# A change to a kernel

A Trainium2 kernel in raw Bass. Each change is traced through the code before it is run; then its result is given, and at the end why.

## The inputs

From the reference program:

~~~python
D_MODEL = 1024
BATCH = 1
SEQ = 256
DEPTH = 2
CHUNK = 64
Q_BLOCK = 128
D_MIX = D_MODEL
D_FF = 2816
CONV_K = 4
EPS = 1e-6
ROPE_THETA = 10000.0
GDN_HEADS = 4
GDN_DK = 64
GDN_DV = 64
GDN_QK_W = GDN_HEADS * GDN_DK
GDN_W = GDN_HEADS * GDN_DV
DIFF_HEADS = 4
DIFF_DH = 32
DIFF_DV = 2 * DIFF_DH
DIFF_QK_W = 2 * DIFF_HEADS * DIFF_DH
DIFF_W = DIFF_HEADS * DIFF_DV
SSD_HEADS = 4
SSD_P = 64
SSD_N = 128
SSD_G = 2
SSD_W = SSD_HEADS * SSD_P
MLSTM_HEADS = 4
MLSTM_DH = 64
MLSTM_W = MLSTM_HEADS * MLSTM_DH
IN_SPLITS = (GDN_QK_W, GDN_QK_W, GDN_W, GDN_W, GDN_HEADS, GDN_HEADS,
             DIFF_QK_W, DIFF_QK_W, DIFF_W,
             SSD_W, SSD_W + 2 * SSD_G * SSD_N, SSD_HEADS,
             MLSTM_W, MLSTM_W, MLSTM_W, MLSTM_W, MLSTM_HEADS, MLSTM_HEADS)
IN_COLS = sum(IN_SPLITS)
_first_inputs = first_inputs
_narrow_inputs = first_inputs
HEAD_DIM = 64
RET_HEADS = 4
RET_DK = 64
RET_DV = 128
DIL_HEADS = 4
SB_HEADS = 4
IN_WIDTH = sum(IN_SIZES)
BLOCK = 128
def setup_inputs(seed=0):
    out = dict(first_inputs(seed))
    for name, value in second_inputs(seed + 1).items():
        if name != "x":
            out[name + "_2"] = value
    return out
def setup_inputs(seed=0):
    import zlib
    import numpy as np
    out = dict(_drawn_inputs(seed))
    spreads = {}
    factors = {'b_ada_2': 2.992}
    for name, (base, spread) in spreads.items():
        noise = np.random.default_rng([zlib.crc32(name.encode()), seed]).standard_normal(out[name].shape)
        drawn = base * np.exp(spread * noise) if base else spread * noise
        out[name] = jnp.asarray(drawn.astype(out[name].dtype))
    for name, factor in factors.items():
        out[name] = (out[name] * factor).astype(out[name].dtype)
    return out
~~~

## The kernel

This version passes the check below. Parts that the changes do not touch are left out, as marked.

~~~python
from contextlib import ExitStack
import numpy as np
import concourse.bass as bass
from concourse import mybir
F32 = mybir.dt.float32
F32R = mybir.dt.float32r
BF16 = mybir.dt.bfloat16
ALU = mybir.AluOpType
ACT = mybir.ActivationFunctionType
AX = mybir.AxisListType.X
P = 128
SEQ = 256
TILES = SEQ // P
D = 1024
KT = D // P
# ... lines 16 to 56 left out
NR = R_GAIN + D
F_CONV, F_CB = 0, 48
NFP = 54
ARENA = 23376
class Steps:
    def __init__(self, sem, names):
        self.sem, self.names, self.turn = sem, names.split(), 0
        assert len(set(self.names)) == len(self.names)
    def at(self, name, use):
        return use * len(self.names) + (self.names.index(name) + 1)
    def done(self, name):
        assert self.names[self.turn] == name, (self.names[self.turn], name)
        self.turn = (self.turn + 1) % len(self.names)
        return self.sem
def over(ap, shape, *dims):
    for d in dims:
        ap = ap.unsqueeze(d)
    return ap.to_broadcast(shape)
def build(nc, t, out):
    ctx = ExitStack()
    def sb(name, shape, dt=F32):
        return ctx.enter_context(nc.sbuf_tensor(name, shape, dt))
    def sem(name):
        return ctx.enter_context(nc.semaphore(name))
    def steps(name, names):
        return Steps(sem(name), names)
    ps = ctx.enter_context(nc.psum_tensor("ps", [P, 8, 512], F32))
    x = sb("x", [P, TILES, D])
    tok = sb("tok", [P, TILES, D])
    hT = sb("hT", [P, 2, KT, SEQ], F32R)
    hT_hi, hT_lo = hT[:, 0, :, :], hT[:, 1, :, :]
    raw = sb("raw", [P, SLOTS, KT * FB])
    w_hi = sb("w_hi", [P, UBUF, UNIT], F32R)
    w_lo = sb("w_lo", [P, UBUF, UNIT], F32R)
    hidden = sb("hidden", [P, 2, 2 * SEQ])
    silu_g, act = hidden[:, 0, :], hidden[:, 1, :]
    act_hi = sb("act_hi", [P, FB // P, SEQ], F32R)
    act_lo = sb("act_lo", [P, FB // P, SEQ], F32R)
    rows = sb("rows", [P, 2, D])
    arena = sb("arena", [P, ARENA])
    base = sb("base", [P, NBASE])
    stat = sb("stat", [P, 8])
    bn = sb("bn", [P, TILES, 2, 6])
    mv = sb("mv", [P, TILES, 2])
    IDENT, TRIU = base[:, C_IDENT:C_IDENT + P], base[:, C_TRIU:C_TRIU + P]
    ONES, SU = base[:, C_ONES:C_ONES + P], base[:, C_SU:C_SU + P]
    TU = base[:, C_TRIU:C_TRIU + SEQ]
    x_ready = sem("x_ready")
    base_in = sem("base_in")
    settled = sem("settled")
    rows_in = sem("rows_in")
    raw_in = [sem(f"raw_in{i}") for i in range(SLOTS)]
    unit_hi, unit_lo = sem("unit_hi"), sem("unit_lo")
    unit_done = sem("unit_done")
    silu_done, act_ready = sem("silu_done"), sem("act_ready")
    gate_part, gate_sum = sem("gate_part"), sem("gate_sum")
    up_part, up_sum = sem("up_part"), sem("up_sum")
    act_split, act_rest = sem("act_split"), sem("act_rest")
    proj_evac = sem("proj_evac")
    pre_t = steps("pre_t", "trans0 trans1a trans1b")
    pre_a, pre_ra = steps("pre_a", "hi0 hi1a hi1b"), steps("pre_ra", "ssq0 root0 ssq1 root1")
    pre_v, pre_rv = steps("pre_v", "tok0 tok1 lo0 lo1a lo1b"), steps("pre_rv", "rstd0 rstd1")
    acc_half = sem("acc_half")
    post_a = steps("post_a", "table ssq0 root0 ssq1 root1")
    post_v = steps("post_v", "gained0 rstd0 gained1 rstd1")
    pre2_v = steps("pre2_v", "scaled")
    bn_done, ln_r = sem("bn_done"), sem("ln_r")
    mod_a = steps("mod_a", "shift scale rows")
    ln_v = steps("ln_v", "gated mixed stats var centred")
    ln_a = steps("ln_a", "root")
    def settle(eng):
        eng.sem_inc(settled, 1)
    def acc(tile):
        return ps[:, 2 * tile:2 * tile + 2, :]
    def home(B, j):
        return (B + (j[1] if isinstance(j, tuple) else j)) % UBUF
    def hi_unit(a, B, j, slot, loads, half, width=UNIT):
        buf = home(B, j)
        if half == 0:
            a.wait_ge(raw_in[slot], loads * 16)
        a.wait_ge(unit_done, B + (j - UBUF + 1 + CREDIT if not isinstance(j, tuple) else j[0] + (j[1] - UBUF + 1 + CREDIT)))
        nc.scalar.activation(w_hi[:, buf, 0:width], raw[:, slot, half * UNIT:half * UNIT + width],
                             ACT.Copy).then_inc(unit_hi, 1)
    def lo_unit(v, B, j, slot, half, width=UNIT):
        buf = home(B, j)
        v.wait_ge(unit_hi, B + (j + 1 if not isinstance(j, tuple) else j[0] + (j[1] + 1)))
        nc.vector.tensor_tensor(w_lo[:, buf, 0:width], raw[:, slot, half * UNIT:half * UNIT + width],
                                w_hi[:, buf, 0:width].bitcast(F32), ALU.subtract).then_inc(unit_lo, 1)
    def first_hi(a, B, loads):
        hi_unit(a, B, 0, 0, loads[0] + 1, 0)
    def first_lo(v, B):
        lo_unit(v, B, 0, 0, 0)
    def unit_ready(pe, which, B, j):
        n = 1 + (CREDIT if which is unit_lo else 0)
# ... lines 151 to 197 left out
    def token_unit(pe, B, j, bank, half, width=FB, chunks=4):
# ... lines 199 to 210 left out
            for k in range(chunks):
                last = nc.tensor.matmul(o, hT_hi[:, 4 * half + k, c], l_[:, k, :], start=False,
                                        stop=(end and tile == 1 and k == chunks - 1))
        last.then_inc(unit_done, 1)
    def row_pair(pe, B, j, left):
        for tile in range(TILES):
            c = slice(tile * P, (tile + 1) * P)
            for i in range(2):
                buf = home(B, j + i)
                unit_ready(pe, unit_hi, B, j + i)
                for part in left[i]:
                    for half in range(2):
                        nc.tensor.matmul(ps[:, 2 * tile + half, :], part[:, c], w_hi[:, buf, half * 512:(half + 1) * 512],
                                         start=False, stop=False)
                unit_ready(pe, unit_lo, B, j + i)
                for half in range(2):
                    last = nc.tensor.matmul(ps[:, 2 * tile + half, :], left[i][0][:, c],
                                            w_lo[:, buf, half * 512:(half + 1) * 512], start=False, stop=i == 1)
                if tile == 1:
                    last.then_inc(unit_done, 1)
            if tile == 0:
                last.then_inc(acc_half, 1)
    def row_unit(pe, B, j, left, start, stop):
        buf = home(B, j)
        unit_ready(pe, unit_hi, B, j)
        for tile in range(TILES):
            c = slice(tile * P, (tile + 1) * P)
            for i, part in enumerate(left):
                for half in range(2):
                    nc.tensor.matmul(ps[:, 2 * tile + half, :], part[:, c], w_hi[:, buf, half * 512:(half + 1) * 512],
                                     start=start and i == 0, stop=False)
        unit_ready(pe, unit_lo, B, j)
        for tile in range(TILES):
            c = slice(tile * P, (tile + 1) * P)
            for half in range(2):
                last = nc.tensor.matmul(ps[:, 2 * tile + half, :], left[0][:, c],
                                        w_lo[:, buf, half * 512:(half + 1) * 512], start=False, stop=stop)
        last.then_inc(unit_done, 1)
    def ffn_load(sp, l, slot, w, i):
        sp.dma_start(raw[:, slot, :], w[bass.ds(l, 1), i, :, :].rearrange("l i p n -> p (l i n)")).then_inc(
            raw_in[slot], 16)
# ... lines 252 to 257 stand in the diff
        ffn_load(sp, l, 0, wg, slice(1, 2))
        sp.wait_ge(unit_lo, B + (4 + CREDIT))
        ffn_load(sp, l, 1, wu, slice(1, 2))
        ffn_load(sp, l, 2, wd, slice(0, 1))
        extra()
        if between:
            between(first_chunk)
        for first, end in FFN_LOOPS[1:] if between else ((2, NF),):
            with sp.Fori(first, end) as i:
                sp.wait_ge(unit_lo, B + i * 6 + (CREDIT - 4))
                ffn_load(sp, l, 0, wg, bass.ds(i, 1))
                sp.wait_ge(unit_lo, B + i * 6 + (CREDIT - 2))
                ffn_load(sp, l, 1, wu, bass.ds(i, 1))
                ffn_load(sp, l, 2, wd, bass.ds(i - 1, 1))
                if between and first == 2:
                    between(i - 1)
        ffn_load(sp, l, 3, wd, slice(NF - 1, NF))
    def ffn_pe(pe, B, f, g):
        left = lambda kk: (act_hi[:, kk, :], act_lo[:, kk, :])
        def gate_up(n, j, entry=False):
            pe.wait_ge(silu_done, n + 1)
            if entry:
                entry_unit(pe, B, g)
                pre_done(pe, g)
            else:
                wide_unit(pe, B, j(0), 4, 0)
            wide_unit(pe, B, j(1), 4, 1)
            pe.wait_ge(act_ready, n + 1)
            wide_unit(pe, B, j(2), 6, 0)
            wide_unit(pe, B, j(3), 6, 1)
        gate_up(f * NF, lambda r: r, True)
        def full_round(i, start):
            gate_up(f * NF + i, lambda r: (i * 6, r - 2))
            pe.wait_ge(act_split, f * NF + i)
            pe.wait_ge(act_rest, f * NF + i + 1)
            row_unit(pe, B, (i * 6, 2), left(0), start, False)
            row_unit(pe, B, (i * 6, 3), left(1), False, False)
        full_round(1, True)
        with pe.Fori(2, NF) as i:
            full_round(i, False)
# ... lines 298 to 304 stand in the diff
            nc.scalar.activation(home[:, 0:FB // P, :].rearrange("p s t -> p (s t)"), act, ACT.Copy).then_inc(act_split, 1)
        def gate_copy(n, done):
            a.wait_ge(unit_done, done)
            a.wait_ge(up_sum, n + 1)
            nc.scalar.activation(part, ps[:, 4:6, SEQ:512], ACT.Copy).then_inc(gate_part, 1)
        def silu(n):
            a.wait_ge(gate_sum, n + 1)
            nc.scalar.activation(silu_g, silu_g, ACT.Silu).then_inc(silu_done, 1)
        def up_copy(n, done):
            a.wait_ge(unit_done, done)
# ... lines 315 to 320 stand in the diff
            for r in range(2):
                hi_unit(a, B, (i * 6, r - 2), 0, loads[0] + i + 1, r)
            up_copy(f * NF + i - 1, B + i * 6 + (CREDIT - 2))
            split_act(f * NF + i - 1, B + i * 6 + (CREDIT - 2))
            for r in range(2, 4):
                hi_unit(a, B, (i * 6, r - 2), 1, loads[1] + i + 1, r - 2)
            gate_copy(f * NF + i, B + i * 6 + CREDIT)
            hi_unit(a, B, (i * 6, 2), 2, loads[2] + i, 0)
            silu(f * NF + i)
            hi_unit(a, B, (i * 6, 3), 2, loads[2] + i, 1)
        up_copy(f * NF + (NF - 1), B + (NF * 6 - 4 + CREDIT))
        hi_unit(a, B, 6 * NF - 2, 3, loads[3] + 1, 0)
        split_act(f * NF + (NF - 1), B + (NF * 6 - 4 + CREDIT), hT_hi)
        hi_unit(a, B, 6 * NF - 1, 3, loads[3] + 1, 1)
    def ffn_dve(v, B, f, between=None):
        def rest_act(n, home=act_lo, hi=act_hi):
            v.wait_ge(act_split, n + 1)
            nc.vector.tensor_tensor(home[:, 0:FB // P, :].rearrange("p s t -> p (s t)"), act,
                                    hi[:, 0:FB // P, :].rearrange("p s t -> p (s t)").bitcast(F32),
                                    ALU.subtract).then_inc(act_rest, 1)
        def halves(z, bank):
            return z.rearrange("p (s t) -> p s t", s=2), ps[:, bank:bank + 2, 0:SEQ]
        def gate_add(n):
            v.wait_ge(act_ready, n + 1)
            v.wait_ge(gate_part, n + 1)
            out_, in_ = halves(silu_g, 4)
            nc.vector.tensor_tensor(out_, in_, part, ALU.add).then_inc(gate_sum, 1)
        def product(n):
            v.wait_ge(up_part, n + 1)
            v.wait_ge(act_rest, n + 1)
            out_, in_ = halves(act, 6)
            nc.vector.tensor_tensor(out_, in_, part, ALU.add).then_inc(up_sum, 1)
            v.wait_ge(silu_done, n + 2)
            v.wait_ge(up_sum, n + 2)
            nc.vector.tensor_tensor(act, silu_g, act, ALU.mult).then_inc(act_ready, 1)
        for r in range(1, 4):
            lo_unit(v, B, r, r // 2, r % 2)
        gate_add(f * NF)
        for first, end in FFN_LOOPS if between else ((1, NF),):
            with v.Fori(first, end) as i:
                for r in range(2):
                    lo_unit(v, B, (i * 6, r - 2), 0, r)
                product(f * NF + i - 1)
                rest_act(f * NF + i - 1)
                for r in range(2, 4):
                    lo_unit(v, B, (i * 6, r - 2), 1, r % 2)
                gate_add(f * NF + i)
                for r in range(4, 6):
                    lo_unit(v, B, (i * 6, r - 2), 2, r % 2)
                if between and first == 1:
                    between(first_chunk)
                if between and first == 2:
                    between(i - 1)
        product(f * NF + (NF - 1))
        lo_unit(v, B, 6 * NF - 2, 3, 0)
        rest_act(f * NF + (NF - 1), hT_lo, hT_hi)
        lo_unit(v, B, 6 * NF - 1, 3, 1)
    def ffn_end(B):
        return unit_done, B + (6 * NF + CREDIT)
    def transposes_pe(tile):
        for k in range(KT):
            c = (k % 2) * SEQ + tile * P
            last = nc.tensor.transpose(ps[:, 4 + k // 2, c:c + P], tok[:, tile, k * P:(k + 1) * P], IDENT)
        return last
    def hT_half(w, i):
        return w[:, 4 * i:4 * i + 4, :].rearrange("p (b k) t -> p b (k t)", b=2)
    def split_hi(a, i, A):
        nc.scalar.activation(hT_half(hT_hi, i), ps[:, 4 + 2 * i:6 + 2 * i, :], ACT.Copy).then_inc(A.done(f"hi{i}"), 1)
    def split_lo(v, i, A, use, V):
        v.wait_ge(A.sem, A.at(f"hi{i}", use))
        nc.vector.tensor_tensor(hT_half(hT_lo, i), ps[:, 4 + 2 * i:6 + 2 * i, :], hT_half(hT_hi, i).bitcast(F32),
                                ALU.subtract).then_inc(V.done(f"lo{i}"), 1)
    def pre_half_hi(pe, g):
        pe.wait_ge(pre_a.sem, pre_a.at("hi1a", g))
    def pre_half_lo(pe, g):
        pe.wait_ge(pre_v.sem, pre_v.at("lo1a", g))
    def pre_done(pe, g):
        pe.wait_ge(pre_v.sem, pre_v.at("lo1b", g))
    def tile_bank(tile):
        return acc(tile).rearrange("p b (k t) -> p b k t", k=4)
    def tile_of(w, tile):
        return w[:, :, tile * P:(tile + 1) * P].rearrange("p (b k) t -> p b k t", b=2)
    def pre_pe(pe, g):
        for tile in range(TILES):
            pe.wait_ge(pre_v.sem, pre_v.at(f"tok{tile}", g))
            for k in range(KT):
                last = nc.tensor.transpose(tile_bank(tile)[:, k // 4, k % 4, :], tok[:, tile, k * P:(k + 1) * P], IDENT)
                if tile == 0 and k == KT - 1:
                    last.then_inc(pre_t.done("trans0"), 1)
                if tile == 1 and k == KT // 2 - 1:
                    last.then_inc(pre_t.done("trans1a"), 1)
        last.then_inc(pre_t.done("trans1b"), 1)
    PIECES = (("0", 0, slice(0, 2)), ("1a", 1, slice(0, 1)), ("1b", 1, slice(1, 2)))
    def pre_hi(a, g):
        for name, tile, b in PIECES:
            a.wait_ge(pre_t.sem, pre_t.at(f"trans{name}", g))
            nc.scalar.activation(tile_of(hT_hi, tile)[:, b], tile_bank(tile)[:, b], ACT.Copy).then_inc(
                pre_a.done(f"hi{name}"), 1)
    def pre_lo(v, g):
        for name, tile, b in PIECES:
            v.wait_ge(pre_a.sem, pre_a.at(f"hi{name}", g))
# ... lines 422 to 428 stand in the diff
                                 accum_out=stat[:, 2 + tile:3 + tile]).then_inc(pre_ra.done(f"ssq{tile}"), 1)
# ... lines 430 to 435 stand in the diff
        for tile in range(TILES):
            v.wait_ge(x_ready, g * 16 + 8 * tile + 8)
            v.wait_ge(pre_ra.sem, pre_ra.at(f"root{tile}", g))
            nc.vector.reciprocal(stat[:, 2 + tile:3 + tile], stat[:, 2 + tile:3 + tile]).then_inc(pre_rv.done(f"rstd{tile}"), 1)
            v.wait_ge(pre_rv.sem, pre_rv.at(f"rstd{tile}", g))
            nc.vector.scalar_tensor_tensor(tok[:, tile, :], x[:, tile, :], stat[:, 2 + tile:3 + tile], rows[:, 1, :],
                                           ALU.mult, ALU.mult).then_inc(pre_v.done(f"tok{tile}"), 1)
        pre_lo(v, g)
    def pre2_act(a, g):
        a.wait_ge(x_ready, g * 16 + 16)
        pre_hi(a, g)
    def pre2_dve(v, g):
        shift, scale1 = mrow[:, 0, :], mrow[:, 1, :]
        v.wait_ge(x_ready, g * 16 + 16)
        v.wait_ge(mod_a.sem, mod_a.at("rows", g - 6))
        nc.vector.tensor_tensor(tok[:], x[:], over(scale1, [P, TILES, D], 1), ALU.mult).then_inc(pre2_v.done("scaled"), 1)
        v.wait_ge(pre2_v.sem, pre2_v.at("scaled", g - 6))
        for tile in range(TILES):
            nc.vector.tensor_tensor(tok[:, tile, :], tok[:, tile, :], shift, ALU.add).then_inc(
                pre_v.done(f"tok{tile}"), 1)
        pre_lo(v, g)
    def post_act(a, g, which, weight, ready):
        nc.scalar.activation(stat[:, 7:8], one[:], ACT.Sqrt).then_inc(post_a.done("table"), 1)
        for tile in range(TILES):
            if tile == 0:
                a.wait_ge(acc_half, g + 1)
            else:
                a.wait_ge(*ready)
            nc.scalar.activation(hidden[:], acc(tile), ACT.Square,
                                 accum_out=stat[:, tile:tile + 1]).then_inc(post_a.done(f"ssq{tile}"), 1)
            a.wait_ge(post_a.sem, post_a.at(f"ssq{tile}", g))
            nc.scalar.activation(stat[:, tile:tile + 1], stat[:, tile:tile + 1], ACT.Sqrt, scale=1.0 / (D * weight ** 2),
                                 bias=eps[:, which:which + 1]).then_inc(post_a.done(f"root{tile}"), 1)
    def post_dve(v, g):
        v.wait_ge(rows_in, g * 16 + 32)
        for tile in range(TILES):
            v.wait_ge(post_a.sem, post_a.at(f"ssq{tile}", g))
            nc.vector.tensor_tensor(tok[:, tile, :].rearrange("p (b n) -> p b n", b=2), acc(tile),
                                    rows[:, 0, :].rearrange("p (b n) -> p b n", b=2),
                                    ALU.mult).then_inc(post_v.done(f"gained{tile}"), 1)
            v.wait_ge(post_a.sem, post_a.at(f"root{tile}", g))
            nc.vector.reciprocal(stat[:, tile:tile + 1], stat[:, tile:tile + 1]).then_inc(post_v.done(f"rstd{tile}"), 1)
            v.wait_ge(post_v.sem, post_v.at(f"rstd{tile}", g))
            nc.vector.scalar_tensor_tensor(x[:, tile, :], tok[:, tile, :], stat[:, tile:tile + 1],
                                           x[:, tile, :], ALU.mult, ALU.add).then_inc(x_ready, 8)
    def ln_act(a, h):
        a.wait_ge(ln_v.sem, ln_v.at("var", h))
        nc.scalar.activation(stat[:, 2:4], stat[:, 0:2], ACT.Sqrt).then_inc(ln_a.done("root"), 1)
    def ln_dve(v, h, ready, gate):
# ... lines 485 to 514 left out
        last.then_inc(x_ready, 16)
    def mixer_load(sp, B, ends, n, src, width=KT * FB):
# ... lines 517 to 521 left out
    def mixer_hi(a, B, ends, n, loads):
        for j, half in mixer_units(ends, n):
            width = UNIT if ends[n] - (ends[n - 1] if n else 0) == 2 else KT * SMALL
            hi_unit(a, B, j, n % SLOTS, loads[n % SLOTS] + (n // SLOTS + 1), half, width)
# ... lines 526 to 543 left out
    def row_of(out, col):
        return nc.tensor.matmul(out, col.to_broadcast([P, P]), IDENT, start=True, stop=True)
    def prefix_row(bank, off, col0, col1):
        nc.tensor.matmul(ps[:, bank, off:off + SEQ], col0.to_broadcast([P, P]), TU, start=True, stop=False)
        return nc.tensor.matmul(ps[:, bank, off + P:off + SEQ], col1.to_broadcast([P, P]), TRIU, start=False, stop=True)
# ... lines 549 to 617 left out
    sq = dS.rearrange("p a b -> p (a b)")[:, 0:TILES * D].rearrange("p (a b) -> p a b", a=TILES)
# ... lines 619 to 885 left out
    def mixer1_act(a, B, loads, l):
# ... lines 887 to 893 left out
        def projection(n):
            mixer_hi(a, B, ENDS1, n + 1, loads)
# ... lines 896 to 906 left out
            else:
                func = ACT.Sigmoid if n == 13 else ACT.Silu if n > 13 else ACT.Copy
# ... lines 909 to 917 left out
        hi_unit(a, B, 1, 0, loads[0] + 1, 1)
# ... lines 919 to 921 left out
        nc.scalar.activation(cv[:, 0:4, :], cv[:, 0:4, :], ACT.Silu).then_inc(A1.done("silu_qk"), 1)
# ... lines 923 to 941 left out
        nc.scalar.activation(cv[:, 4:6, :], cv[:, 4:6, :], ACT.Silu).then_inc(A1.done("silu_v"), 1)
# ... lines 943 to 948 left out
        for c in range(6):
            last = nc.scalar.activation(cv[:, 6 + c, :], cv[:, 6 + c, :], ACT.Silu, bias=fp[:, F_CB + c:F_CB + c + 1])
# ... lines 951 to 983 left out
        nc.scalar.activation(sq[:, :, SEQ:D], mix[:, :, SEQ:D], ACT.Square).then_inc(A1.done("sq1"), 1)
# ... lines 985 to 995 left out
        for n in range(IN1 + 1, IN1 + WO):
            mixer_hi(a, B, ENDS1, n, loads)
# ... lines 998 to 1016 left out
    def convolve(v, after, chunks, names, between=None):
# ... lines 1018 to 1021 left out
        for k in range(1, 4):
            if between:
                between(k)
# ... lines 1025 to 1030 left out
    def mixer1_dve(v, B, l):
# ... lines 1032 to 1083 left out
        nc.vector.tensor_tensor(sp_x, sp_x, sp_e, ALU.add).then_inc(V1.done("sp"), 1)
# ... lines 1085 to 1239 left out
        for tile, part in enumerate((slice(0, P), slice(P, 384))):
# ... lines 1241 to 1252 left out
        gain = par[:, R_GAIN:R_GAIN + D]
# ... lines 1254 to 1271 left out
        nc.vector.tensor_tensor(mix[:, :, 768:D].rearrange("p a (h d) -> p a h d", h=H), o65[:, :, :, 0:64],
# ... lines 1273 to 1277 left out
        nc.vector.tensor_tensor(mix[:, :, 768:D], mix[:, :, 768:D], o_m, ALU.mult).then_inc(V1.done("pre_gate"), 1)
# ... lines 1279 to 1301 left out
        norms(1, slice(SEQ, D), over(gain[:, SEQ:D], [P, TILES, D - SEQ], 1))
# ... lines 1303 to 1319 left out
    mrow = m2.take(3, D)
    mark2 = m2.at
    ada_w = m2.take(3 * D)
    m2.at = max(m2.at, PART_AT)
    part = m2.take(2, SEQ)
    m2.at = mark2
    rot_in = m2.take(TILES, 4 * SEQ)
    rot = m2.take(TILES, 4 * SEQ)
    half = m2.take(TILES, 512)
    m2.at = mark2
    b1, b2, b3 = (m2.take(H, 384) for _ in range(3))
    m2.at = mark2 + 5 * 1024
    rqk = m2.take(8, SEQ)
    b4 = rqk.rearrange("p a b -> p (a b)")[:, 0:H * 384].rearrange("p (a b) -> p a b", a=H)
    sqk = m2.take(4, SEQ)
    v_r, g_r = m2.take(TILES, 512), m2.take(TILES, 512)
    v_2, v_b = m2.take(TILES, SEQ), m2.take(TILES, SEQ)
    bn8 = m2.take(8, 6)
    mv8 = m2.take(8, 2)
    rstd8 = m2.take(8)
    max2 = m2.take(TILES, H)
    sum2 = m2.take(TILES, H)
    SL, NEGC, CNT = con2[:, C2_SL:C2_SL + P], con2[:, C2_NEGC:C2_NEGC + 384], con2[:, C2_CNT:C2_CNT + 384]
    RET = con2[:, C2_RET:C2_RET + H * 384].rearrange("p (h n) -> p h n", h=H)
    ROT = con2[:, C2_ROT:C2_ROT + 256].rearrange("p (z t k n) -> p z t k n", z=2, t=2, k=2)
    c_in, cond_done = sem("c_in"), sem("cond_done")
    ada_acc = sem("ada_acc")
    ada_in = sem("ada_in")
    cols_v, mod_t = sem("cols_v"), sem("mod_t")
    T2 = steps("mix2_t", "qkt sc_r zt sc_d o_r between trans_d o_d o_b trans")
    A2 = steps("mix2_a", "rqk abs_b e_b l_b exp_d root_r pT exp_b o_b hi0 hi1")
    V2 = steps("mix2_v", "ra1 rb1 rc1 rd1 re1 rf1 ra2 rb2 rc2 rd2 re2 rf2 w_r mask_d max_d sub_d stats_r aggr_r var_r sp_b t_b "
                         "rstd_r norm_r cnt_d sum_d rec_d exp_arg gated o_d lo0 lo1")
    G2 = steps("mix2_g", "keep a")
    def chunk_sp(sp, n, k, stage):
        if k is first_chunk:
            sp.wait_ge(x_ready, stage * 16 + 16)
        k_ = 0 if k is first_chunk else k
        sp.wait_ge(ada_acc, n * KT + k_ + 1)
        sp.dma_start(ada_w, t["w_ada"][n:n + 1, slice(0, 1) if k is first_chunk else bass.ds(k, 1), :, :]
                     .rearrange("h k p n -> p (h k n)")).then_inc(ada_in, 16)
    first_chunk = object()
# ... lines 1362 to 1367 stand in the diff
                block, block, 1.0, cond[:], ALU.mult, ALU.mult,
                accum_out=modc[:, n, b:b + 1] if k is first_chunk else modc[:, n, bass.ds(k * 3 + b, 1)])
        last.then_inc(ada_acc, 1)
    def cols_pool(p, n):
        p.wait_ge(ada_acc, n * KT + (KT + 1))
        p.wait_ge(bias_in, 16)
        nc.gpsimd.tensor_tensor(modc[:, n, :], modc[:, n, :], bcol[:, n, :], ALU.add).then_inc(cols_v, 1)
    def mod_act(a, h, half):
        two = "p (b n) -> p b n"
        a.wait_ge(mod_t, 3 * h + 1)
        nc.scalar.activation(mrow[:, 0, :].rearrange(two, b=2), ps[:, 0:2, :], ACT.Copy).then_inc(mod_a.done("shift"), 1)
        a.wait_ge(mod_t, 3 * h + 2)
        nc.scalar.activation(mrow[:, 1, :].rearrange(two, b=2), ps[:, 2:4, :], ACT.Identity,
                             bias=one[:]).then_inc(mod_a.done("scale"), 1)
        a.wait_ge(mod_t, 3 * h + 3)
        nc.scalar.activation(mrow[:, 2, :].rearrange(two, b=2), ps[:, 4:6, :], ACT.Identity, scale=0.5 if half else 1.0,
                             bias=half1[:] if half else one[:]).then_inc(mod_a.done("rows"), 1)
    def mod_pe(pe, h):
        pe.wait_ge(cols_v, GROUPS if h > 4 else 5 if h > 3 else 4)
        if h:
            pe.wait_ge(ln_v.sem, ln_v.at("gated", h - 1))
        else:
            pe.wait_ge(x_ready, 6 * 16 + 16)
        for part in range(3):
            for k in range(KT):
                last = row_of(ps[:, 2 * part + k // 4, (k % 4) * P:(k % 4 + 1) * P],
                              modc[:, h, part * KT + k:part * KT + k + 1])
            last.then_inc(mod_t, 1)
    def mixer2_sp(sp, B, l, extra):
        for n in range(IN2 + WO):
            if n == SLOTS:
                extra()
            name, i = ("w_in_2", n) if n < IN2 else ("w_out_2", n - IN2)
            mixer_load(sp, B, ENDS2, n, t[name][bass.ds(l, 1), i:i + 1, :, :].rearrange("l i p n -> p (l i n)"))
    def mixer2_pe(pe, B, l, g):
        def after(S, name):
            pe.wait_ge(S.sem, S.at(name, l))
        for n in range(IN2):
            pe.wait_ge(proj_evac, l * IN2 + (DEPTH * IN1 + n + 1))
            for j, half_ in mixer_units(ENDS2, n):
                if n == 0:
                    (pre_done if half_ else pre_half_lo)(pe, g)
# ... lines 1410 to 1443 left out
        last.then_inc(T2.done("between"), 1)
# ... lines 1445 to 1469 left out
    def mixer2_act(a, B, loads, l):
        def after(S, name):
            a.wait_ge(S.sem, S.at(name, l))
        for n in range(IN2):
            if n == 0:
                hi_unit(a, B, 1, 0, loads[0] + 1, 1)
            mixer_hi(a, B, ENDS2, n + 1, loads)
# ... lines 1477 to 1485 left out
            elif n < 10:
                last = nc.scalar.activation(g_r[:, :, (n - 8) * SEQ:(n - 7) * SEQ], two, ACT.Silu)
# ... lines 1488 to 1509 left out
        nc.scalar.activation(mix[:, :, 768:D], ps[:, 5, :].rearrange("p (a b) -> p a b", a=2),
# ... lines 1511 to 1514 left out
        for n in range(IN2 + 1, IN2 + WO):
            mixer_hi(a, B, ENDS2, n, loads)
    def mixer2_dve(v, B, l):
# ... lines 1518 to 1533 left out
        part = (slice(0, P), slice(P, 384))
# ... lines 1535 to 1577 left out
        after(T2, "between")
# ... lines 1579 to 1583 left out
                                ps[:, 0, :].rearrange("p (a h d) -> p a h d", a=2, h=H),
                                over(sum2, [P, TILES, H, 64], 3), ALU.mult).then_inc(V2.done("o_d"), 1)
        for i in range(2):
            split_lo(v, i, A2, l, V2)
        for n in range(IN2 + 1, IN2 + WO):
            mixer_lo(v, B, ENDS2, n)
    def mixer2_pool(p, l):
        def after(S, name):
            p.wait_ge(S.sem, S.at(name, l))
        after(V2, "t_b")
        d_ = diag(b3)
        nc.gpsimd.tensor_tensor(d_, d_, over(SU, [P, H, 2, P], 1, 1), ALU.mult).then_inc(G2.done("keep"), 1)
        after(A2, "exp_b")
        d_ = diag(b4)
        nc.gpsimd.tensor_tensor(d_, d_, over(SU, [P, H, 2, P], 1, 1), ALU.mult).then_inc(G2.done("a"), 1)
    eps = sb("eps", [P, 2])
    one, half1 = sb("one", [P, 1]), sb("half1", [P, 1])
    cond = sb("cond", [P, D])
    first = sb("first", [P, 9])
    modc = sb("modc", [P, GROUPS, MODC])
    bcol = sb("bcol", [P, GROUPS, MODC])
    bias_in = sem("bias_in")
    one_set = sem("one_set")
    out_sent = sem("out_sent")
    def rows_load(sp, g):
        sp.dma_start(rows[:].rearrange("p a b -> p (a b)"),
                     t["rows"][bass.ds(g + 1, 1), :].to_broadcast([P, 2 * D])).then_inc(rows_in, 16)
    block = ctx.enter_context(nc.Block())
    def units1(l):
        B = l * LU1
        return B, B + FU, B + (FU + ENDS1[-1])
    def units2(l):
        B = l * LU2 + DEPTH * LU1
        return B, B + FU, B + (FU + ENDS2[-1])
    def loads(l, mix, base):
        first = [l * (2 * n + mix) + b for n, b in zip(FFN_LOADS, base)]
        return first, [a + n for a, n in zip(first, FFN_LOADS)], [a + (n + mix) for a, n in zip(first, FFN_LOADS)]
    def loads1(l):
        return loads(l, MIX1, [0] * SLOTS)
    def loads2(l):
        return loads(l, MIX2, [DEPTH * (2 * n + MIX1) for n in FFN_LOADS])
    def ada_sp(sp, n, stage):
        return lambda k: chunk_sp(sp, n, k, stage)
    @block.sync
# ... lines 1628 to 1634 stand in the diff
            sp.wait_ge(pre_v.sem, pre_v.at("tok1", g))
            rows_load(sp, g)
        def layer_rows(l):
            norm_rows(l * 3)
            sp.dma_start(par, t["par"][bass.ds(l, 1), :].to_broadcast([P, NR])).then_inc(par_in, 16)
            sp.dma_start(fp, t["fpar"][bass.ds(l, 1), :, :].rearrange("l p n -> p (l n)")).then_inc(par_in, 16)
            if l == 0:
                sp.dma_start(con, t["con1"][:, NBASE:N1]).then_inc(con_in, 16)
                sp.dma_start(bcol[:], t["b_ada"]).then_inc(bias_in, 16)
        def half_rows(g):
            sp.wait_ge(x_ready, g * 16 + 16)
            rows_load(sp, g)
            if g == 6:
                sp.dma_start(con2, t["con2"][:, :]).then_inc(con_in, 16)
        for l in range(DEPTH):
            B = units1(l)
            ffn_sp(sp, B[0], l, t["g1"], t["u1"], t["d1"], lambda: layer_rows(l), ada_sp(sp, l * 2, l * 3))
            mixer1_sp(sp, B[1], l, lambda: norm_rows(l * 3 + 1))
            ffn_sp(sp, B[2], l, t["g2"], t["u2"], t["d2"], lambda: norm_rows(l * 3 + 2),
                   ada_sp(sp, l * 2 + 1, l * 3 + 2))
        for l in range(DEPTH):
            B = units2(l)
            ffn_sp(sp, B[0], l, t["g3"], t["u3"], t["d3"], lambda: half_rows(l * 3 + 6),
                   ada_sp(sp, 4, 6) if l == 0 else None)
            mixer2_sp(sp, B[1], l, lambda: half_rows(l * 3 + 7))
            ffn_sp(sp, B[2], l, t["g4"], t["u4"], t["d4"], lambda: half_rows(l * 3 + 8),
                   ada_sp(sp, 5, 8) if l == 0 else None)
        sp.wait_ge(x_ready, 12 * 16 + 16)
        sp.dma_start(out.rearrange("(a p) d -> p a d", p=P), x[:]).then_inc(out_sent, 16)
        sp.wait_ge(out_sent, 16)
    @block.tensor
    def _(pe):
        pe.wait_ge(base_in, 16)
        pre_pe(pe, 0)
        for l in range(DEPTH):
            g = l * 3
            B = units1(l)
            ffn_pe(pe, B[0], l * 2, g)
            pre_pe(pe, g + 1)
            mixer1_pe(pe, B[1], l, g + 1)
            pre_pe(pe, g + 2)
            ffn_pe(pe, B[2], l * 2 + 1, g + 2)
            if l == 0:
                pre_pe(pe, g + 3)
        mod_pe(pe, 0)
        for l in range(DEPTH):
            g, h = l * 3 + 6, l * 3
            B = units2(l)
            pre_pe(pe, g)
            ffn_pe(pe, B[0], l * 2 + 4, g)
            mod_pe(pe, h + 1)
            pre_pe(pe, g + 1)
            mixer2_pe(pe, B[1], l, g + 1)
            mod_pe(pe, h + 2)
            pre_pe(pe, g + 2)
            ffn_pe(pe, B[2], l * 2 + 5, g + 2)
            if l == 0:
                mod_pe(pe, h + 3)
# ... lines 1693 to 1706 stand in the diff
            mixer1_act(a, B[1], n[1], l)
            first_hi(a, B[2], n[2])
            post_act(a, g + 1, 0, 1.0, (unit_done, B[2] + CREDIT))
            pre_act(a, g + 2)
            ffn_act(a, B[2], n[2], l * 2 + 1)
            if l == 0:
                first_hi(a, units1(1)[0], loads1(1)[0])
            else:
                first_hi(a, units2(0)[0], loads2(0)[0])
            post_act(a, g + 2, 1, 0.5, ffn_end(B[2]))
            if l == 0:
                pre_act(a, g + 3)
        mod_act(a, 0, True)
        for l in range(DEPTH):
            g, h = l * 3 + 6, l * 3
            B, n = units2(l), loads2(l)
            pre2_act(a, g)
            ffn_act(a, B[0], n[0], l * 2 + 4)
            first_hi(a, B[1], n[1])
            ln_act(a, h)
            mod_act(a, h + 1, False)
            pre2_act(a, g + 1)
            mixer2_act(a, B[1], n[1], l)
            first_hi(a, B[2], n[2])
            ln_act(a, h + 1)
            mod_act(a, h + 2, True)
            pre2_act(a, g + 2)
            ffn_act(a, B[2], n[2], l * 2 + 5)
            if l == 0:
                first_hi(a, units2(1)[0], loads2(1)[0])
            ln_act(a, h + 2)
            if l == 0:
                mod_act(a, h + 3, True)
    @block.vector
    def _(v):
        nc.vector.memset(one[:], 1.0).then_inc(one_set, 1)
        nc.vector.memset(half1[:], 0.5).then_inc(one_set, 1)
        nc.vector.memset(eps[:, 0:1], EPS).then_inc(one_set, 1)
        nc.vector.memset(eps[:, 1:2], EPS / 0.25).then_inc(one_set, 1)
        nc.vector.memset(v_m[:, :, :, 64:65], 1.0).then_inc(ones_set, 1)
# ... lines 1747 to 1755 stand in the diff
            ffn_dve(v, B[0], l * 2, lambda k: chunk_dve(v, l * 2, k))
            first_lo(v, B[1])
            post_dve(v, g)
            pre_dve(v, g + 1)
            mixer1_dve(v, B[1], l)
            first_lo(v, B[2])
            post_dve(v, g + 1)
            pre_dve(v, g + 2)
            ffn_dve(v, B[2], l * 2 + 1, lambda k: chunk_dve(v, l * 2 + 1, k))
            first_lo(v, units1(1)[0] if l == 0 else units2(0)[0])
            post_dve(v, g + 2)
            if l == 0:
                pre_dve(v, g + 3)
        for l in range(DEPTH):
            g, h = l * 3 + 6, l * 3
            B = units2(l)
            pre2_dve(v, g)
            ffn_dve(v, B[0], l * 2 + 4, (lambda k: chunk_dve(v, 4, k)) if l == 0 else None)
            first_lo(v, B[1])
            ln_dve(v, h, ffn_end(B[0]), mrow[:, 2, :])
            pre2_dve(v, g + 1)
            v.wait_ge(con_in, 32)
            mixer2_dve(v, B[1], l)
            first_lo(v, B[2])
            ln_dve(v, h + 1, (unit_done, B[2] + CREDIT), mrow[:, 2, :])
            pre2_dve(v, g + 2)
            ffn_dve(v, B[2], l * 2 + 5, (lambda k: chunk_dve(v, 5, k)) if l == 0 else None)
            if l == 0:
                first_lo(v, units2(1)[0])
            ln_dve(v, h + 2, ffn_end(B[2]), mrow[:, 2, :])
    @block.gpsimd
    def _(p):
        for l in range(DEPTH):
            cols_pool(p, l * 2)
            mixer1_pool(p, l)
            cols_pool(p, l * 2 + 1)
        cols_pool(p, 4)
        mixer2_pool(p, 0)
        cols_pool(p, 5)
        mixer2_pool(p, 1)
    ctx.close()
# ... lines 1797 to 1850 left out
def layout(i):
# ... lines 1852 to 1868 left out
    a["w_ada"] = (i["w_ada_2"].reshape(DEPTH, D, 3, KT, 3, P).transpose(0, 2, 3, 5, 4, 1).reshape(GROUPS, KT, P, 3 * D))
    a["b_ada"] = i["b_ada_2"].reshape(GROUPS, MODC, P).transpose(2, 0, 1)
    a["c"] = i["c_2"].reshape(1, D)
    pre_g = np.stack([i[f"{s}_pre_g"] for s in ("ffn1", "mix", "ffn2")], 1).reshape(6, 1, D)
    post_g = np.stack([i[f"{s}_post_g"] for s in ("ffn1", "mix", "ffn2")], 1).reshape(6, 1, D)
    none = np.zeros((1, 1, D), np.float32)
    r1 = np.concatenate([np.concatenate([none, post_g]), np.concatenate([pre_g, none])], 1)
    r2 = np.stack([i["ln_gain_2"], i["ln_bias_2"]], 2).reshape(6, 2, D)
    a["rows"] = np.concatenate([r1, r2]).reshape(13, 2 * D)
# ... lines 1878 to 1889 left out
def kernel(**inputs):
# ... lines 1891 to 1895 left out
    out = nc.dram_tensor("out", (SEQ, D), F32, kind="ExternalOutput").ap()
    build(nc, t, out)
    r = _run(nc, [{f"in_{k}": v for k, v in arrays.items()}], core_ids=[0])
    return r.results[0]["out"].reshape(1, SEQ, D)
~~~

## The check

Each version is built for the chip and then run in the instruction-level simulator with its race detector on. The run must end, and the outputs must be finite and agree with the reference within bounds. A version can fail by a data race, a semaphore race, a deadlock, NaN or inf, wrong values, a read of memory that it has not written, or a refusal by the build. The simulator fills memory that was never written with NaN and refuses most reads of bytes that still belong to an earlier tile. The race detector takes semaphore waits and drains, with what follows from them, as order. Queue order serves between TensorE's matmuls and transposes, except in the row-tile case below; on another engine it does not order a compute instruction's write after an earlier compute instruction's read, whatever the distance. It also counts as data races, when nothing orders them, two engines on one PSUM bank and 32-partition quadrant, reads included; two matmuls from different row tiles of one tiling mode into one bank and quadrant; and two Pool instructions in which different Q7 cores both read or both write the same 16 partitions, the cores being counted from each operand's start partition. A wait on an engine's compute instruction covers its earlier compute instructions. Most reads of SBUF or PSUM bytes last written under another tensor's name are refused, padding included.

## Change 1, to the kernel above

~~~diff
--- before.py
+++ after.py
@@ -252,6 +252,8 @@
     def ffn_sp(sp, B, l, wg, wu, wd, extra, between=None):
         sp.wait_ge(unit_lo, B + (CREDIT - 6))
         ffn_load(sp, l, 0, wg, slice(0, 1))
+        if B == 0:
+            sp.dma_start(cond[:], t["c"][:, :].to_broadcast([P, D])).then_inc(c_in, 16)
         sp.wait_ge(unit_lo, B + (CREDIT - 4))
         ffn_load(sp, l, 1, wu, slice(0, 1))
         sp.wait_ge(unit_lo, B + (2 + CREDIT))
@@ -298,7 +300,10 @@
         pe.wait_ge(act_split, f * NF + NF)
         pe.wait_ge(act_rest, f * NF + NF + 1)
         row_pair(pe, B, 6 * NF - 2, [(hT_hi[:, kk, :], hT_lo[:, kk, :]) for kk in range(2)])
-    def ffn_act(a, B, loads, f):
+    def cond_act(a):
+        a.wait_ge(c_in, 16)
+        nc.scalar.activation(cond[:], cond[:], ACT.Silu).then_inc(cond_done, 1)
+    def ffn_act(a, B, loads, f, once=None):
         def split_act(n, done, home=act_hi):
             a.wait_ge(act_ready, n + 2)
             a.wait_ge(unit_done, done)
@@ -315,6 +320,8 @@
             nc.scalar.activation(part, ps[:, 6:8, SEQ:512], ACT.Copy).then_inc(up_part, 1)
         for r in range(1, 4):
             hi_unit(a, B, r, r // 2, loads[r // 2] + 1, r % 2)
+        if once:
+            once()
         gate_copy(f * NF, B + (2 + CREDIT))
         silu(f * NF)
         with a.Fori(1, NF) as i:
@@ -422,7 +429,7 @@
             nc.vector.tensor_tensor(tile_of(hT_lo, tile)[:, b], tile_bank(tile)[:, b],
                                     tile_of(hT_hi, tile)[:, b].bitcast(F32), ALU.subtract).then_inc(
                                         pre_v.done(f"lo{name}"), 1)
-    def pre_act(a, g):
+    def pre_act(a, g, between=None):
         for tile in range(TILES):
             a.wait_ge(x_ready, g * 16 + 8 * tile + 8)
             nc.scalar.activation(hidden[:].rearrange("p a b -> p (a b)"), x[:, tile, :], ACT.Square,
@@ -430,6 +437,8 @@
             a.wait_ge(pre_ra.sem, pre_ra.at(f"ssq{tile}", g))
             nc.scalar.activation(stat[:, 2 + tile:3 + tile], stat[:, 2 + tile:3 + tile], ACT.Sqrt, scale=1.0 / D,
                                  bias=eps[:, 0:1]).then_inc(pre_ra.done(f"root{tile}"), 1)
+        if between:
+            between()
         pre_hi(a, g)
     def pre_dve(v, g):
         v.wait_ge(rows_in, g * 16 + 16)
@@ -1362,6 +1371,8 @@
     def chunk_dve(v, n, k):
         k_ = 0 if k is first_chunk else k
         v.wait_ge(ada_in, n * (KT * 16) + k_ * 16 + 16)
+        if n == 0 and k is first_chunk:
+            v.wait_ge(cond_done, 1)
         for b in range(3):
             block = ada_w[:, b * D:(b + 1) * D]
             last = nc.vector.scalar_tensor_tensor(
@@ -1628,7 +1639,6 @@
     def _(sp):
         sp.dma_start(x[:], t["x"].rearrange("(a p) d -> p a d", p=P)).then_inc(x_ready, 16)
         sp.dma_start(base[:], t["con1"][:, 0:NBASE]).then_inc(base_in, 16)
-        sp.dma_start(cond[:], t["c"][:, :].to_broadcast([P, D])).then_inc(c_in, 16)
         sp.dma_start(rows[:].rearrange("p a b -> p (a b)"),
                      t["rows"][0:1, :].to_broadcast([P, 2 * D])).then_inc(rows_in, 16)
         def norm_rows(g):
@@ -1693,14 +1703,11 @@
     @block.scalar
     def _(a):
         a.wait_ge(one_set, 4)
-        a.wait_ge(c_in, 16)
-        nc.scalar.activation(cond[:], cond[:], ACT.Silu).then_inc(cond_done, 1)
-        first_hi(a, units1(0)[0], loads1(0)[0])
-        pre_act(a, 0)
+        pre_act(a, 0, lambda: first_hi(a, units1(0)[0], loads1(0)[0]))
         for l in range(DEPTH):
             g = l * 3
             B, n = units1(l), loads1(l)
-            ffn_act(a, B[0], n[0], l * 2)
+            ffn_act(a, B[0], n[0], l * 2, (lambda: cond_act(a)) if l == 0 else None)
             first_hi(a, B[1], n[1])
             post_act(a, g, 1, 0.5, ffn_end(B[0]))
             pre_act(a, g + 1)
@@ -1747,9 +1754,8 @@
         for i, (credit, n) in enumerate(((unit_lo, CREDIT), (unit_done, CREDIT), (silu_done, 1), (act_ready, 1),
                                          (proj_evac, 4), (ada_acc, 1), (up_sum, 1), (act_rest, 1))):
             nc.vector.memset(first[:, i:i + 1], 0.0).then_inc(credit, n)
+        pre_dve(v, 0)
         first_lo(v, units1(0)[0])
-        pre_dve(v, 0)
-        v.wait_ge(cond_done, 1)
         for l in range(DEPTH):
             g = l * 3
             B = units1(l)
~~~

### Trace

1. The hunks in order.
   - `ffn_sp`: a DMA into `cond` (`c_in` +16) after the slot 0 load, when `B == 0`.
   - `cond_act` is new: it waits on `c_in`, runs Silu in place on `cond` and increments `cond_done`. `ffn_act` gains `once`.
   - `ffn_act`: `once()` runs after units 1 to 3 and before the first `gate_copy`.
   - `pre_act`: `between` runs after both roots and before `pre_hi`.
   - `chunk_dve`: a wait `cond_done >= 1` for `n == 0` and the first chunk.
   - Sync block: the early `cond` load is removed.
   - Scalar block: the `c_in` wait and Silu are removed from the top, `first_hi` moves into `pre_act(a, 0)`, and layer 0's first FFN gets `cond_act`.
   - Vector block: `pre_dve(v, 0)` moves before `first_lo`, and the `cond_done` wait is removed.

2. Does the `cond` load happen exactly once? `units1(l)` gives `B = l * LU1`, with `l` from a Python `range`, so `B[0]` is 0 only for l = 0. `B[2]` adds `FU + ENDS1[-1]`, and `units2(0)[0]` is `DEPTH * LU1`; both are positive. One DMA is emitted and `c_in` reaches 16. `cond_act` is passed only at l = 0 in the first FFN, so `cond_done` reaches 1. The counts match.

3. Can the new DMA be held up? Before it stands `sp.wait_ge(unit_lo, B + (CREDIT - 6))`. The Vector credit memset adds `CREDIT` to `unit_lo` before `pre_dve` starts, so this passes without any unit. `ffn_load` slot 0 does not wait further, and the `cond` DMA follows. The next load, slot 1, needs `CREDIT - 4`, also met by credit. Nothing here waits for ACT.

4. Who reads `cond`, and after what? The DMA writes it; `a.wait_ge(c_in, 16)` demands the full increment, which the Trainium skill's DMA page says means all data landed. ACT rewrites it in place as one elementwise instruction from SBUF to SBUF, which is legal. The printed Vector read is `scalar_tensor_tensor(... cond[:] ...)` in `chunk_dve`. The first such call is `between(first_chunk)` under `first == 1` at l = 0, where n = 0, and the new `v.wait_ge(cond_done, 1)` stands before it. Calls for k = 1 onward and n = 1 to 5 are later on the same engine, after that wait. No printed line writes `cond` again. The moved wait therefore covers every printed reader.

5. Could the ACT move deadlock at start? ACT now runs: `one_set >= 4`; `x_ready >= 8`, Square, Sqrt; `x_ready >= 16`, Square, Sqrt; then `first_hi`; then `pre_hi`. `first_hi` needs `raw_in[0] >= 16`, supplied by step 3, and `unit_done >= 0 - UBUF + 1 + CREDIT`, at most `CREDIT`, supplied by the memsets. `pre_hi` needs `trans0`, which needs `tok0`, which needs `root0` and `rows_in >= 16`. The roots precede `first_hi` and the row load is unconditional. PE needs `base_in`, also unconditional.

6. The Vector side: credits, then `pre_dve(v, 0)`. It does `rstd0`, `tok0`, `rstd1`, `tok1`, then `pre_lo` waits `hi0`, `hi1a`, `hi1b`. ACT reaches those after `first_hi`, which does not wait on `first_lo`. Then `first_lo` waits `unit_hi >= 1`, already reached. Nothing on ACT or SP that `pre_dve` or the delayed `first_lo` needs waits for `first_lo`: the slot 0 reload and the SP slot 2 load need the later counts `CREDIT + 2` and `CREDIT + 4`, which come from low units 0 to 3 after the delay. The startup chain ends.

7. Does anything consume `w_lo` unit 0 assuming it precedes `lo1b`? Formerly `lo0` of the unit came before `pre_lo` on the Vector queue, so a PE wait on `pre_done` would have covered it. Now it comes later. The printed consumers call `unit_ready(pe, unit_lo, ...)` explicitly before each `w_lo` matmul, as in `row_unit` and `row_pair`, with n = 1 + CREDIT for unit 0. `entry_unit`, the consumer here, is among the left-out lines, so its wait cannot be confirmed. The printed helper takes exactly the needed arguments, but this place stays a residual risk.

8. ACT units 1 to 3, then `cond_act`. Unit r waits `unit_done >= r - UBUF + 1 + CREDIT`. If that exceeded the credit it would need PE to finish early units, and those depend on `pre_lo`, unit 0 hi and unit 0 lo, not on `cond`. Slot 1 data needs only credit, as in step 3. `cond_act` then waits on a DMA already issued. The Vector engine, before its loop, runs `lo_unit` 1 to 3 and `gate_add`, which waits `gate_part`. ACT produces `gate_part` after `cond_act`, before which it does not depend on Vector's first chunk. Thus the Vector wait on `cond_done` in the single trip of the first loop is met by an increment already behind `gate_part`.

9. Shared scratch: does ACT's Square into `hidden` now meet another writer? `gate_add` writes `silu_g` only after `gate_part`, which is later on ACT than both Squares. `first_hi` touches `w_hi` and `raw` slot 0, apart from `hidden` and `stat`. `stat[:, 2:4]` passes to Vector through `root0` and `root1`, ahead of its reciprocals. PSUM banks 0 to 3 keep `trans` and `hi` waits unchanged.

10. Did the removed waits cover something else? The `c_in` wait covered only the `cond` DMA; DMAs on one queue are not ordered by queue. The constants `eps` remain under `one_set >= 4`. `x_ready >= 8` at g = 0 precedes the read of tile 0 while the DMA adds 16. The Trainium skill's DMA page warns that an intermediate count does not say which bytes landed. Those waits are unchanged, and the removed `c_in` wait never completed the `x` transfer under that rule, so the change does not remove an order there. The removed Vector `cond_done` wait stood after `pre_dve(v, 0)`, and each ACT result used by `pre_dve` has its own step wait.

11. Build checks: `Steps.done` order is kept, since `between` sits between `pre_ra` and `pre_a` calls and `first_hi` uses no `Steps`. The names `cond`, `c_in` and `cond_done` are assigned before the engine blocks call the closures. There is no new allocation.

12. The riskiest printed new access is Vector's first read of `cond`, closed by `v.wait_ge(cond_done, 1)` after `a.wait_ge(c_in, 16)`. The riskiest unprinted place is the `w_lo` wait in `entry_unit`; if missing, a race would follow. The printed lines support a forecast that the version passes.

Verdict before the run: it passes the check (chance of passing: 87 in 100).

### Result

The version failed with a semaphore race.

~~~text
SemaphoreRace: Activation (I-8675) waits for semaphore $100 x_ready >= 8, which can be met part-way through SP (I-52) (incremented it to 16): on hardware the wait may pass before all of it has landed.
~~~

## Trying a fix

The message names ACT's wait `x_ready >= 8` and the SP DMA that raises the semaphore to 16. In `pre_act(a, 0)`, tile 0 computes 0 * 16 + 0 + 8 = 8, but the initial load of `x` is one DMA with +16, so 8 can be reached with data outstanding. In the base, ACT first waited for all 16 of `c_in`, from a DMA issued behind `x` on the SP queue; that was the check's likely order. Removing that top-level wait exposed the slip, which step 10 dismissed. One repair is to demand the full 16 at g = 0, while later groups keep 8 per tile from `post_dve`. `pre_dve` has the same partial wait and now runs before `first_lo`'s wait on ACT, so both helpers need it. Restoring the early `c_in` wait would undo the change's purpose.

~~~diff
--- before.py
+++ after.py
@@ -432,5 +432,5 @@
     def pre_act(a, g, between=None):
         for tile in range(TILES):
-            a.wait_ge(x_ready, g * 16 + 8 * tile + 8)
+            a.wait_ge(x_ready, max(16, g * 16 + 8 * tile + 8))
             nc.scalar.activation(hidden[:].rearrange("p a b -> p (a b)"), x[:, tile, :], ACT.Square,
                                  accum_out=stat[:, 2 + tile:3 + tile]).then_inc(pre_ra.done(f"ssq{tile}"), 1)
@@ -444,5 +444,5 @@
         v.wait_ge(rows_in, g * 16 + 16)
         for tile in range(TILES):
-            v.wait_ge(x_ready, g * 16 + 8 * tile + 8)
+            v.wait_ge(x_ready, max(16, g * 16 + 8 * tile + 8))
             v.wait_ge(pre_ra.sem, pre_ra.at(f"root{tile}", g))
             nc.vector.reciprocal(stat[:, 2 + tile:3 + tile], stat[:, 2 + tile:3 + tile]).then_inc(pre_rv.done(f"rstd{tile}"), 1)
~~~

At g = 0 both tiles now wait for 16 on ACT and Vector, which only the complete load supplies, because the next increment comes from `post_dve` after this work. For g = 1 the values remain 24 and 32, and later ones are unchanged. The load is unconditional, so no new cycle arises. The remaining risk is an order the removed early waits also gave, or a missing low-unit wait in the unprinted `entry_unit`; a pass is likely. Chance of passing: 88 in 100.

The patched version passed the check.

The run confirms that waiting for 16 at g = 0 removes the fault; the patched version was not run on a chip. It cures the fault and gives up no part of the change. "so both helpers need it" is unproven: the message names only Activation, `pre_dve` first waits `rows_in >= 16`, and its reads of `x` also follow `root0`, which comes after ACT's full wait. No run tested that hunk alone. "Removing that top-level wait exposed the slip" tells only half: `first_hi` with its wait on `raw_in[0]` also moved behind the Squares, and in its old place that wait would still have covered the load of `x`.

## Why change 1 failed

The Trainium skill's DMA page gives the deciding rule: an increment lands only after the same SDMA engine's earlier writes, and the printed shapes put 128 partitions outermost, so k = 16. A full count on a later SP load therefore implied that `x` had landed. Two such waits protected ACT's Square: the one on `c_in`, and `raw_in[0]` in `first_hi`. The change moves both behind the Squares.

A chip could be harmed: at 8, half the engines may still be writing, and Square reads all 128 partitions.

The trace in hindsight. Step 10 reached the place and closed it wrongly: "the removed `c_in` wait never completed the `x` transfer under that rule, so the change does not remove an order there". It cited the warning about intermediate counts, but took "DMAs on one queue are not ordered by queue" as the whole rule and left out the strongly ordered increment. Comparing ACT's waits before its first read of `x` would have shown the loss: `c_in` and `raw_in[0]` before the change, only `one_set` and the partial count after.

Step 5 listed "`x_ready >= 8`, Square" purely as a liveness check. Step 12 then called Vector's first read of `cond` the riskiest printed access; it was ACT's first read of `x`. The removed Vector `cond_done` wait stood after `pre_dve(v, 0)`, so it ordered none of Vector's first reads of `x`; the moved `first_lo` did, through `unit_hi`. Vector still has `rows_in >= 16`, from another later SP DMA.

Step 7's doubt about unit 0 is no shown fault: the patched version keeps `pre_dve` before `first_lo` and passed.

To carry over. When a change removes or postpones a wait on a later DMA, look for an earlier DMA whose own wait is missing or asks for less than its full increment. Check whether the removed wait, by a full count on a DMA that runs behind it on every SDMA engine it uses, was what completed it.
